# A change to a kernel

A Trainium2 kernel in raw Bass. Each change is traced through the code before it is run; then its result is given, and at the end why.

## The inputs

From the reference program:

~~~python
D_MODEL = 2048
BATCH = 1
SEQ = 256
DEPTH = 1
CHUNK = 64
D_MIX = D_MODEL
D_A = D_MIX // 2
D_B = D_MIX - D_A
GROUP_DIM = 64
N_GROUPS_A = D_A // GROUP_DIM
N_GROUPS_B = D_B // GROUP_DIM
CONV_A_WIDTH = 3
CONV_B_WIDTH = 31
D_IN = 3 * D_A + 2 * D_B
D_FF = 4 * D_MODEL
EPS = 1e-6
HEAD_DIM = 128
H_A = 4
H_B = 6
H_C = 6
N_HEADS = H_A + H_B + H_C
H_SOFT = H_B + H_C
MIX_WIDTH = N_HEADS * HEAD_DIM
N_BRANCH = 3
D_FF_2 = -(-(8 * D_MODEL) // (3 * 256)) * 256
Q_BLOCK = 128
MOBA_BLOCK = 256
MOBA_TOPK = 3
MOBA_Q_CHUNK = 32
DILATIONS = ((128, 1), (512, 4), (2048, 16))
BAND_BLOCK = 128
N_BUCKETS = 32
MAX_DISTANCE = 2048
RMS_EPS = 1e-6
NEG_INF = -1e30
_drawn_inputs = setup_inputs
def setup_inputs(seed=0):
    out = dict(first_inputs(seed))
    for name, value in second_inputs(seed + 1).items():
        if name != "x":
            out[name + "_2"] = value
    return out
def setup_inputs(seed=0):
    import zlib
    import numpy as np
    out = dict(_drawn_inputs(seed))
    spreads = {}
    factors = {'ln_b_gain': 5.358,
     'ln_b_bias': 6.458,
     'mix_post_gain': 3.519,
     'mlp_pre_gain': 4.043,
     'mlp_post_gain': 4.452,
     'g_mix_2': 8.0,
     'q_gain_2': 8.0,
     'k_gain_2': 8.0,
     'g_ffn_2': 6.31}
    for name, (base, spread) in spreads.items():
        noise = np.random.default_rng([zlib.crc32(name.encode()), seed]).standard_normal(out[name].shape)
        drawn = base * np.exp(spread * noise) if base else spread * noise
        out[name] = __import__('jax').numpy.asarray(drawn.astype(out[name].dtype))
    for name, factor in factors.items():
        out[name] = (out[name] * factor).astype(out[name].dtype)
    return out
~~~

## The kernel

This version passes the check below. Parts that the changes do not touch are left out, as marked.

~~~python
from contextlib import ExitStack
import concourse.bass as bass
import numpy as np
from concourse import mybir
F32 = mybir.dt.float32
F32R = mybir.dt.float32r
U16 = mybir.dt.uint16
ACT = mybir.ActivationFunctionType
ALU = mybir.AluOpType
AX = mybir.AxisListType
P = 128
D = 2048
S = 256
TT = S // P
W = 512
NCH = D // W
RING = 4
KS = 2
KT = D // P
SPU = KT // KS
# ... lines 21 to 29 left out
FF1 = 4 * D
FF2 = 5632
NH = 16
H_STICK, H_BLOCK, H_DIL = 4, 6, 6
H_SOFT = H_BLOCK + H_DIL
QSCALE = float(P) ** -0.5
LINE = 384
G_MIXPRE, G_MLPPRE, G_MIX2, G_FFN2 = 0, 16, 32, 48
G_CBIAS, G_LNG, G_LNB, G_CONVA = 64, 72, 80, 88
G_CONVB = 112
G_QG, G_KG = 360, 372
U_IN, U_OUT, U_MLP, U_QK, U_V, U_G0, U_B0, U_J, U_OUT2, U_FF = 0, 10, 14, 46, 54, 58, 61, 64, 82, 86
G_IN, G_OUT, G_MLP, G_QK, G_V, G_G0, G_B0, G_J, G_OUT2, G_FF = 0, 80, 112, 368, 432, 464, 488, 496, 592, 624
# ... lines 43 to 52 stand in the diff
def build_program(nc, t):
    ctx = ExitStack()
    with ctx:
        base = -(-nc.sbuf_base // 32) * 32
        ctx.enter_context(nc.sbuf_tensor("arena", [P, 207 * 256], F32))
        def at(name, kb, shape, dt=F32):
            return nc.alloc_sbuf_tensor_at(name, shape, dt, offset=base + int(kb * 1024))
        def ps(name, shape):
            return ctx.enter_context(nc.psum_tensor(name, shape, F32))
        def sem(name):
            return ctx.enter_context(nc.semaphore(name))
        raw = at("raw", 0, [P, RING, KS, W])
        w_hi = at("w_hi", 16, [P, RING, KS, W], F32R)
# ... lines 66 to 76 left out
        yt = at("yt", 120, [P, 2, 2, S])
        wide = at("wide", 112, [P, TT, NCH, W])
        fold = at("fold", 124, [P, 4, S])
        vv = at("vv", 112, [P, TT, D])
        h = at("h", 128, [P, TT, NCH, W])
        gT = at("gT", 144, [P, CT, K_B - 1 + S])
        sq = at("sq", 144, [P, CT, S])
        cvT = at("cvT", 153.5, [P, CT, K_A - 1 + S])
        convb = at("convb", 162, [P, CT, S])
        dg = at("dg", 170, [P, TT, P])
        yb = at("yb", 153.5, [P, CT, S])
        tap_sum = [at("tap_sum0", 88, [P, 4, S]), at("tap_sum1", 92, [P, 4, S]),
                   at("tap_sum2", 104, [P, 4, S]), at("tap_sum3", 108, [P, 4, S])]
# ... lines 90 to 96 stand in the diff
        qkT = at("qkT", 144, [P, 2 * NH, S])
        m_hi = at("m_hi", 144, [P, KT, S], F32R)
        m_lo = at("m_lo", 160, [P, KT, S], F32R)
        gain = at("gain", 176, [P, D])
        gate = at("gate", 176, [P, 3, TT, W])
        ev = at("ev", 188, [P, 2, TT, W])
        zz = at("zz", 196, [P, TT, W])
        bias = at("bias", 188, [P, 2, S])
        cnt = at("cnt", 190, [P, 3 * P])
        past = at("past", 191.5, [P, S])
        tri = at("tri", 192.5, [P, P])
        x0 = at("x0", 193, [P, 3 * P])
        x1 = at("x1", 194.5, [P, 3 * P])
# ... lines 110 to 121 left out
        qkg = at("qkg", 206.125, [P, 2 * NH])
# ... lines 123 to 132 left out
        tp = ps("tp", [P, 2, W])
        sc = ps("sc", [P, W])
        po = ps("po", [P, W])
        turn_banks = ((tp[:, 0, :], tp[:, 1, :]), (sc[:, :], po[:, :]))
# ... lines 137 to 141 left out
        turned = sem("turned")
        split_hi = sem("split_hi")
        split_lo = sem("split_lo")
        took = sem("took")
        z_ready = sem("z_ready")
        planes_ready = sem("planes_ready")
        planes_turned = sem("planes_turned")
        join_done = sem("join_done")
# ... lines 150 to 159 left out
        consts_in = sem("consts_in")
# ... lines 161 to 168 left out
        rs_ok = sem("rs_ok")
# ... lines 170 to 183 left out
        qpool = sem("qpool")
# ... lines 185 to 206 left out
        for n in range(NH + 1):
# ... lines 208 to 213 left out
            if n < H_STICK:
                for stage in ("abs", "exp", "log"):
                    n_act += 1
                    att_act_at[stage, n] = n_act
                for stage, ops in (("min", 1), ("logb", 1), ("log1", 1), ("masked", 2)):
                    n_dve += ops
                    att_dve_at[stage, n] = n_dve
            elif n < NH:
# ... lines 222 to 224 left out
                for stage, ops in (("logits", 2), ("max", 2), ("neg", 1), *counted, ("recip", 1),
                                   ("prob", 2)):
                    n_dve += ops
                    att_dve_at[stage, n] = n_dve
        def att_points(u, i):
            slot = (u - U_V) * SPU + i
# ... lines 231 to 238 left out
        def _(sp):
# ... lines 240 to 246 left out
            def turn_planes(n, stage):
                for tk in range(TT):
                    sp.wait_ge(planes_ready, 2 * n + tk + 1)
                    sp.dma_start(
                        planesT[stage].rearrange("p t k s -> p (t k) s")[:, :, tk * P:(tk + 1) * P],
                        planes[stage][:, tk].rearrange("p t c -> p (t c)"), transpose=True
                    ).then_inc(planes_turned, 16)
# ... lines 254 to 274 left out
            with sp.Fori(0, NCH // 2) as j:
                src = w_out[:, :, bass.ds(sp.snap(j * (2 * W)), 2 * W)]
                for i in range(2 * SPU):
                    part, unit, s = i // SPU, i // RING % 2, i % RING
                    load(i, G_OUT + j * (2 * SPU) + i,
                         src[:, ks(part * RING + s), unit * W:(unit + 1) * W])
            for b in range(FF1 // D):
                g = G_MLP + b * (2 * NCH * SPU)
                for v in range(2 * NCH):
                    if 0 <= v - 2 < NCH:
                        turn_planes(X_MLP + b * NCH + v - 2, "ff")
                    for s in range(SPU):
                        c0 = v % NCH * W
                        src = (w_up[:, ks(s), b * D + c0:b * D + c0 + W] if v < NCH
                               else w_down[:, b * KT + KS * s:b * KT + KS * s + KS, c0:c0 + W])
# ... lines 290 to 297 stand in the diff
                    g = G_G0 + b * SPU + s
                    load(g, g, w_in2[:, ks(s), (3 + b) * D:(3 + b) * D + W])
            for s in range(SPU):
                load(s, G_B0 + s, w_br[:, ks(s), 0:W])
            for j in range(1, NCH):
                g = G_J - 4 * SPU + j * (4 * SPU)
                for b in range(3):
                    for s in range(SPU):
                        if (b, s) == (1, 1):
                            turn_planes(X_M + j - 1, "mix")
                        c0 = (3 + b) * D + j * W
                        load(s, g + (b * SPU + s), w_in2[:, ks(s), c0:c0 + W])
                for s in range(SPU):
                    load(s, g + (3 * SPU + s), w_br[:, ks(s), j * W:(j + 1) * W])
            for j in range(NCH):
                for s in range(SPU):
                    if (j, s) == (1, 1):
                        turn_planes(X_M + 3, "mix")
                    if j > 1 and s == 0:
                        turn_planes(X_N3 + j - 2, "mix")
                    load(s, G_OUT2 + j * SPU + s, w_out2[:, ks(s), j * W:(j + 1) * W])
            for b in range(2):
                g = G_FF + b * (3 * NCH * SPU)
                for v in range(3 * NCH):
                    if b == 0 and v < 2:
                        turn_planes(X_N3 + 2 + v, "mix")
                    if v % 2 and 3 <= v < 2 * NCH + 3:
                        turn_planes(X_FF + b * NCH + (v - 3) // 2, "ff")
# ... lines 326 to 333 left out
            for j in range(6):
                if j in (3, 5):
                    turn_planes(X_FF + 2 * NCH + (j - 3) // 2, "ff")
# ... lines 337 to 349 left out
        def _(pe):
# ... lines 351 to 369 left out
            def turn(src, need, free=None, banks=turn_banks[0]):
                pe.wait_ge(*need)
                for g in range(2):
                    if free is not None:
                        pe.wait_ge(free[0], free[1] + g)
                    for k in range(2):
                        for tk in range(TT):
                            c = (2 * g + k) * P
                            tr = nc.tensor.transpose(
                                banks[g][:, (2 * k + tk) * P:(2 * k + tk + 1) * P],
                                src[:, tk, c:c + P], ident[:, :])
                    tr.then_inc(turned, 1)
# ... lines 382 to 392 left out
            def turn_residual(g, u, need, split0):
                keep_up(u, 21 if u == U_MLP else 27)
                for c in range(NCH):
                    free = (split_lo, split0 + 2 * c - 3) if c > 1 else None
                    turn(h[:, :, c, :], need[c], free, turn_banks[c % 2])
# ... lines 398 to 406 left out
            def in_product(u):
                if u in (2, 4, 6, 8):
                    i = u // 2
                    turn(zz, (z_ready, i), (took, 2 * i - 3) if i > 1 else None)
                elif u in (9, 10):
                    turn(ev[:, u % 2 ^ 1], (evacuated, u), (took, 7) if u == 9 else (ya, 1))
# ... lines 413 to 456 left out
                        continue
                    slots(gj, u + j, 0, SPU, a_hi, a_lo, pair=j % 2)
                for j in range(NCH):
                    gj = g + (NCH + j) * SPU
                    split0 = sp_ if j == 0 else None
                    slots(gj, u + (NCH + j), 0, SPU, b_hi, b_lo, split0=split0, pair=j % 2)
            mlp_block(0, True)
            for b in range(1, FF1 // D):
                mlp_block(b, False)
            turn_residual(G_QK, U_QK, [(h_ready, NCH + c + 1) for c in range(NCH)], S_N2)
            pe.wait_ge(split_lo, S_N2 + SPU)
            for i in range(NCH):
                for p_ in range(2):
# ... lines 470 to 483 stand in the diff
                        mm = nc.tensor.matmul(sc[:, S:S + P], k_of(n)[:, P:S], q_of(n)[:, P:S],
                                              start=True, stop=True)
                    else:
                        nc.tensor.matmul(sc[:, 0:S], q_of(n)[:, P:S], k_of(n), start=True, stop=True)
                        mm = nc.tensor.matmul(sc[:, S:S + P], q_of(n)[:, 0:P], k_of(n)[:, 0:P],
                                              start=True, stop=True)
                    mm.then_inc(scored, 1)
                m = n - 1
                if 0 <= m < H_STICK:
                    if m == 0:
                        pe.wait_ge(consts_in, 48)
                    pe.wait_ge(att_dve, att_dve_at["masked", m])
                    after = tp[:, m % 2, :]
# ... lines 497 to 499 left out
                    nc.tensor.matmul(after[:, S:S + P], tri[:, :], x2[:, S:S + P], start=True,
                                     stop=True).then_inc(turned, 1)
                elif H_STICK <= m < NH:
                    pe.wait_ge(att_dve, att_dve_at["prob", m])
                    for to, frm in ((0, S), (P, 0), (S, P)):
                        tr = nc.tensor.transpose(tp[:, m % 2, to:to + P], x2[:, frm:frm + P],
                                                 ident[:, :])
                    tr.then_inc(turned, 1)
                m = n - 2
                if m >= 0:
                    if m % 4 == 0:
                        pe.wait_ge(evacuated, U_V + m // 4 + 1)
                    if m < H_STICK:
                        pe.wait_ge(att_dve, att_dve_at["weight", m])
                    else:
                        pe.wait_ge(took, K_ATT + m - H_STICK + 1)
# ... lines 516 to 520 left out
            for u in range(U_V, U_B0):
                g = G_V + (u - U_V) * SPU
                for s in range(SPU - 2 if u == U_V else 0, SPU):
# ... lines 524 to 542 left out
            def ff_block(b, pairs, down_slots):
# ... lines 544 to 549 left out
                for j in range(NCH):
# ... lines 551 to 553 left out
                    if j == 0 and b == 2:
                        turn(zz, (z_ready, z + pairs))
# ... lines 556 to 560 left out
        def _(act):
            def ticks(g0, s_from, s_to, ring0=0):
                for s in range(s_from, s_to):
                    ring = (ring0 + s) % RING
                    if isinstance(g0, int):
                        act.wait_ge(landed[ring], 16 * ((g0 + s) // RING + 1))
                        if g0 + s >= RING:
                            act.wait_ge(slot_used, g0 + s - RING + 1)
                    else:
                        act.wait_ge(landed[ring], g0 * 4 + 16 * (s // RING + 1))
                        act.wait_ge(slot_used, g0 + (s - RING + 1))
                    nc.scalar.activation(w_hi[:, ring], raw[:, ring], ACT.Copy).then_inc(hi_ready, 1)
            def evacuate(pair, used, dst, n=None, func=ACT.Copy):
                act.wait_ge(slot_used, used)
                if n is None:
                    nc.scalar.activation(dst, acc[:, pair], func).then_inc(evacuated, 1)
                    return
                for tk in range(TT):
                    a_ = nc.scalar.activation(dst[:, tk], acc[:, pair, tk], func,
                                              scale=rs[:, n, tk:tk + 1])
                a_.then_inc(evacuated, 1)
            def split(turned0, dst, k0, gain0=None, banks=turn_banks[0]):
                for g in range(2):
                    act.wait_ge(turned, turned0 + (g + 1))
                    if gain0 is None:
                        nc.scalar.activation(dst[:, bass.ds(k0 + 2 * g, 2), :].rearrange(
                            "p k s -> p (k s)"), banks[g], ACT.Copy).then_inc(split_hi, 1)
                        continue
                    for k in range(2):
                        kt = k0 + 2 * g + k
                        a_ = nc.scalar.activation(dst[:, kt, :], banks[g][:, k * S:(k + 1) * S],
                                                  ACT.Copy,
                                                  scale=cols[:, gain0 + kt:gain0 + kt + 1])
                    a_.then_inc(split_hi, 1)
            def join_planes(n, stage, free):
                act.wait_ge(planes_turned, 32 * (n + 1))
                act.wait_ge(*free)
                for q in range(2):
                    nc.scalar.activation(
                        joined[stage][:, 2 * q:2 * q + 2, :].rearrange("p k s -> p (k s)").bitcast(
                            U16).rearrange("p (s t) -> p t s", t=2),
                        planesT[stage][:, :, 2 * q:2 * q + 2, :].rearrange("p t k s -> p t (k s)"),
                        ACT.Copy).then_inc(join_done, 1)
            def round_joined(n, stage, dst, k0, gain0=None):
                for q in range(2):
                    act.wait_ge(join_done, 2 * n + q + 1)
                    if gain0 is None:
                        nc.scalar.activation(dst[:, bass.ds(k0 + 2 * q, 2), :],
                                             joined[stage][:, 2 * q:2 * q + 2, :], ACT.Copy
                                             ).then_inc(split_hi, 1)
                        continue
                    for k in (2 * q, 2 * q + 1):
                        a_ = nc.scalar.activation(dst[:, k0 + k, :], joined[stage][:, k, :],
                                                  ACT.Copy,
                                                  scale=cols[:, gain0 + k0 + k:gain0 + k0 + k + 1])
                    a_.then_inc(split_hi, 1)
# ... lines 617 to 624 left out
            nc.scalar.activation(den[:, :], half[:, :], ACT.Copy)
            act.wait_ge(pre_in, 16)
            def xt_hi(s):
                act.wait_ge(xt_in[s], 16)
                for kt in (KS * s, KS * s + 1):
                    a_ = nc.scalar.activation(a_hi[:, kt, :], xt[:, kt, :], ACT.Copy,
                                              scale=cols[:, G_MIXPRE + kt:G_MIXPRE + kt + 1])
                a_.then_inc(split_hi, 1)
# ... lines 633 to 639 left out
            def scale_taps():
                for i, (half_, k) in enumerate(SCALED):
                    act.wait_ge(took, 2 * half_ + 2)
                    p_ = i // 2
                    if i % 2 == 0:
                        dst = tap_sum[p_ % SUM_RING]
                        if p_ >= SUM_RING:
                            act.wait_ge(pair_added, p_ - SUM_RING + 1)
                    else:
                        dst = tap_add[p_ % ADD_RING]
                        if p_ >= ADD_RING:
                            before = p_ - ADD_RING
                            act.wait_ge(pair_sum[before % SUM_RING], 16 * (before // SUM_RING + 1))
                    for q in range(4):
                        c = 4 * half_ + q
                        a_ = nc.scalar.activation(dst[:, q, :], gT[:, c, k:k + S],
                                                  ACT.Copy, scale=tap_weight(c, k))
                        if q == 3:
                            a_.then_inc(conv_scaled, 1)
                        yield
            taps = scale_taps()
            def evacuate_in(u):
                if u == 0:
                    act.wait_ge(rs_ok, 1)
                if u in (2, 4, 6, 8):
                    act.wait_ge(z_ready, u // 2)
                gates = u in (1, 3)
                evacuate(u % 2, G_IN + (u + 1) * SPU, ev[:, u % 2], 0, ACT.Sigmoid if gates else ACT.Copy)
            def take_product(i):
# ... lines 669 to 671 left out
                for g in range(2):
                    act.wait_ge(turned, T_IN + 2 * i + g + 1)
                    nc.scalar.activation(dst[:, c0 + 2 * g:c0 + 2 * g + 2, pad:pad + S],
                                         tp[:, g, :].rearrange("p (c s) -> p c s", c=2),
                                         ACT.Copy).then_inc(took, 1)
            for u in range(10):
# ... lines 678 to 709 left out
                if u >= 8:
                    for g in range(2):
                        act.wait_ge(ya, 2 * (u - 8) + g + 1)
                        k0 = 4 * (u - 8) + 2 * g
                        nc.scalar.activation(b_hi[:, k0:k0 + 2, :], yt[:, g], ACT.Copy
                                             ).then_inc(split_hi, 1)
            ticks(G_OUT, RING + 1, RING + 2)
            for c in range(CT):
                if c % 4 == 0:
                    act.wait_ge(ln_dve, 6 + c // 4)
                nc.scalar.activation(yb[:, c, :], convb[:, c, :], ACT.Silu,
                                     scale=cols[:, G_LNG + c:G_LNG + c + 1],
                                     bias=cols[:, G_LNB + c:G_LNB + c + 1]).then_inc(ln_act, 1)
                if c % 2:
                    act.wait_ge(ln_act, 2 + c + 1)
                    nc.scalar.activation(b_hi[:, CT + c - 1:CT + c + 1, :], yb[:, c - 1:c + 1, :],
                                         ACT.Copy).then_inc(split_hi, 1)
                if c % 4 == 3:
                    ticks(G_OUT, RING + 2 + c // 4, RING + 3 + c // 4)
            for j in range(NCH):
# ... lines 730 to 738 left out
                evacuate(j % 2, g + (3 + j % 2) * RING, ev[:, j % 2])
                act.wait_ge(evacuated, U_OUT + j + 1)
                squares(1, j, ev[:, j % 2], 8 + 2 * j)
# ... lines 742 to 749 left out
            residual(2, G_MLP, T_N1, G_MLPPRE, 16)
            def mlp_block(b, last=False):
                g = G_MLP + b * (2 * NCH * SPU)
                def unit_ticks(v, s_from, s_to):
                    if 1 <= v <= NCH:
                        ticks(g, RING + v * SPU, RING + v * SPU + 3)
                        n = X_MLP + b * NCH + (v - 1)
                        join_planes(n, "ff", (split_lo, S_MLP + b * (2 * NCH) + 2 * (v - 1)))
                        round_joined(n, "ff", b_hi, 4 * (v - 1))
                        s_from = 3
                    ticks(g, RING + v * SPU + s_from, RING + v * SPU + s_to)
                for j in range(NCH):
                    first = isinstance(b, int) and b + j == 0
                    unit_ticks(j, RING if first else 0, SPU)
                    act.wait_ge(rs_ok, 3)
                    act.wait_ge(z_ready, b * NCH + (4 + j))
                    act.wait_ge(ev_read, b * NCH + 4)
                    evacuate(j % 2, g + (j + 1) * SPU, ev[:, j % 2], 2)
                for j in range(NCH):
                    unit_ticks(NCH + j, 0, SPU - (last and j == NCH - 1))
                    act.wait_ge(z_ready, b * NCH + 8)
                    act.wait_ge(ev_read, b * NCH + (4 + j))
                    evacuate(j % 2, g + (NCH + j + 1) * SPU, ev[:, j % 2])
                    act.wait_ge(ev_read, b * NCH + (4 + j + 1))
                    squares(3, j, wide[:, :, j], b * (2 * NCH) + (24 + 2 * j))
            mlp_block(0)
            with act.Fori(1, FF1 // D - 1) as b:
# ... lines 777 to 801 stand in the diff
                    nc.scalar.activation(x0[:, :], x0[:, :], ACT.Exp).then_inc(att_act, 1)
                elif H_STICK < n <= NH:
                    act.wait_ge(turned, T_ATT + n)
                    act.wait_ge(valued, n - 1)
                    nc.scalar.activation(pT[:, :], tp[:, (n - 1) % 2, 0:3 * P], ACT.Copy
                                         ).then_inc(took, 1)
                if n >= 2:
                    act.wait_ge(valued, n - 1)
                    nc.scalar.activation(b_hi[:, n - 2, :], po[:, 0:S], ACT.Copy).then_inc(split_hi, 1)
                if n < H_STICK:
                    act.wait_ge(scored, n + 1)
                    if n:
                        act.wait_ge(att_dve, att_dve_at["weight", n - 1])
                    nc.scalar.activation(x0[:, :], sc[:, 0:3 * P], ACT.Abs, scale=QSCALE
                                         ).then_inc(att_act, 1)
                    act.wait_ge(att_act, att_act_at["abs", n])
                    nc.scalar.activation(x0[:, :], x0[:, :], ACT.Exp, scale=-1.0).then_inc(att_act, 1)
                    act.wait_ge(att_act, att_act_at["exp", n])
                    nc.scalar.activation(x0[:, :], x0[:, :], ACT.Ln, bias=1.0).then_inc(att_act, 1)
                elif n < NH:
                    act.wait_ge(att_dve, att_dve_at["neg", n])
                    for i, (a_, b_) in enumerate(((0, S), (S, 3 * P))):
                        own = n < H_STICK + H_BLOCK
                        e_ = nc.scalar.activation(x1[:, a_:b_], x0[:, a_:b_], ACT.Exp,
                                                  bias=nmx[:, i:i + 1],
                                                  accum_out=den[:, i:i + 1] if own else None)
                    e_.then_inc(att_act, 1)
            for u in range(U_V, U_B0):
# ... lines 830 to 837 stand in the diff
                if j < NCH:
                    evacuate(u % 2, g + SPU, vv[:, :, j * W:(j + 1) * W], 4)
                else:
                    evacuate(u % 2, g + SPU, gate[:, j - NCH], 4)
            def merge(g, mstep0, z0, pair0):
                s0 = 0
                for b, n in enumerate(BR_SLOTS):
                    ticks(g, RING + s0, RING + s0 + n)
                    s0 += n
                    act.wait_ge(z_ready, z0)
                    if b == 2:
                        act.wait_ge(mstep, mstep0 + 1)
                    p_ = (pair0 + b) % 2
                    evacuate(p_, g + s0, ev[:, p_])
# ... lines 852 to 855 left out
            with act.Fori(1, NCH) as j:
                g = G_J - 4 * SPU + j * (4 * SPU)
                for b in range(3):
                    ticks(g, RING + b * SPU, RING + b * SPU + 3)
                    if b == 0:
                        join_planes(X_M - 1 + j, "mix", (split_lo, S_M - 2 + j * 2))
                        round_joined(X_M - 1 + j, "mix", m_hi, j * 4 - 4)
                    ticks(g, RING + b * SPU + 3, RING + (b + 1) * SPU)
                    act.wait_ge(z_ready, j + 28)
                    evacuate(b % 2, g + (b + 1) * SPU, gate[:, b], 4, ACT.Sigmoid)
                merge(g + 3 * SPU, j * 4, j + 28, 1)
            def turn_mid(c):
                join_planes(X_N3 + c, "mix", (split_lo, S_M + 8 + 2 * c))
                round_joined(X_N3 + c, "mix", a_hi, 4 * c, G_FFN2)
                squares(5, c, h[:, :, c], 64 + 2 * c)
            for j in range(NCH):
                g = G_OUT2 + j * SPU
                ticks(g, RING, RING + 3)
                if j == 0:
                    join_planes(X_M + 3, "mix", (split_lo, S_M + 6))
                    round_joined(X_M + 3, "mix", m_hi, 12)
# ... lines 877 to 879 left out
                act.wait_ge(z_ready, 32)
                if j > 1:
                    act.wait_ge(h_ready, 2 * NCH + j - 1)
                evacuate(j % 2, g + SPU, ev[:, j % 2])
            def ff_block(g, b, pairs, down_slots, last):
                z, r = 32 + b * NCH, 4 + 16 + b * NCH
                def join(n):
                    join_planes(X_FF + b * NCH + n, "ff",
                                (split_lo, S_FF + b * (2 * NCH) + 2 * n))
                    round_joined(X_FF + b * NCH + n, "ff", b_hi, 4 * n)
                for j in range(2 * pairs):
# ... lines 891 to 896 left out
                    act.wait_ge(rs_ok, 6)
                    if j % 2 == 0:
                        act.wait_ge(z_ready, z + j // 2)
                        act.wait_ge(ev_read, r)
                    evacuate(j % 2, g + (j + 1) * SPU, ev[:, j % 2], 5,
                             ACT.Copy if j % 2 else ACT.Silu)
                if last:
                    split(T_FF, b_hi, 4 * (pairs - 1))
                s0 = 2 * pairs * SPU
                for j in range(NCH):
# ... lines 907 to 914 left out
                    act.wait_ge(z_ready, z + pairs)
# ... lines 916 to 920 left out
                    evacuate(j % 2, g + s0, ev[:, j % 2])
# ... lines 922 to 925 left out
        def _(dve):
# ... lines 927 to 931 left out
            def ticks(g0, s_from, s_to):
                for s in range(s_from, s_to):
                    tick(g0, s)
            def split(split0, hi, lo, k0, gain0=None, banks=turn_banks[0]):
                for g in range(2):
                    dve.wait_ge(split_hi, split0 + (g + 1))
                    if gain0 is None:
                        hi_, lo_ = (x[:, bass.ds(k0 + 2 * g, 2), :].rearrange("p k s -> p (k s)")
# ... lines 940 to 950 left out
            def part_planes(stage, src, ready):
                dve.wait_ge(*ready)
                for tk in range(TT):
                    nc.vector.tensor_copy(planes[stage][:, tk], src[:, tk].bitcast(U16).rearrange(
                        "p (c t) -> p t c", t=2)).then_inc(planes_ready, 1)
            def split_joined(split0, stage, hi, lo, k0, gain0=None):
                for q in range(2):
                    dve.wait_ge(split_hi, split0 + (q + 1))
                    if gain0 is None:
                        nc.vector.tensor_tensor(lo[:, bass.ds(k0 + 2 * q, 2), :],
                                                joined[stage][:, 2 * q:2 * q + 2, :],
                                                hi[:, bass.ds(k0 + 2 * q, 2), :].bitcast(F32),
                                                ALU.subtract).then_inc(split_lo, 1)
                        continue
                    for k in (2 * q, 2 * q + 1):
                        v = nc.vector.scalar_tensor_tensor(
                            lo[:, k0 + k, :], joined[stage][:, k, :],
# ... lines 968 to 976 left out
            nc.vector.memset(qkg[:, :], 1.0).then_inc(step0, 1)
# ... lines 978 to 992 left out
            def taps_direct():
                for half_ in range(2):
                    dve.wait_ge(took, 2 * half_ + 2)
# ... lines 996 to 1010 left out
            def taps_short(half_):
                dve.wait_ge(took, 4 + 2 * half_ + 2)
# ... lines 1013 to 1026 left out
            def add_pair(p_):
                half_ = p_ // HALF_PAIRS
                dve.wait_ge(conv[half_], direct_done[half_])
                if p_:
                    dve.wait_ge(pair_added, p_)
                dve.wait_ge(pair_sum[p_ % SUM_RING], 16 * (p_ // SUM_RING + 1))
                part = convb[:, 4 * half_:4 * half_ + 4, :]
                nc.vector.tensor_tensor(part, part, tap_sum[p_ % SUM_RING][:, :, :], ALU.add
                                        ).then_inc(pair_added, 1)
                pairs_done[0] = p_ + 1
# ... lines 1037 to 1059 left out
            def in_gated(u):
                dve.wait_ge(evacuated, u + 1)
                if u > 1:
                    dve.wait_ge(turned, T_IN + u - 1)
                nc.vector.tensor_tensor(zz[:, :, :], ev[:, 0], ev[:, 1], ALU.mult
                                        ).then_inc(z_ready, 1)
            for u in range(10):
                for s in range(0 if u else RING, SPU):
                    if u == 9 and s == 5:
                        for p_ in range(pairs_done[0], PAIRS):
                            add_pair(p_)
# ... lines 1071 to 1090 left out
                if u == 1:
                    dve.wait_ge(cols_in, 16)
                    dve.wait_ge(step0, 1)
                    nc.vector.tensor_copy(qkg[:, H_STICK:NH], cols[:, G_QG:G_QG + H_SOFT]
                                          ).then_inc(step0, 1)
                    nc.vector.tensor_copy(qkg[:, NH + H_STICK:2 * NH], cols[:, G_KG:G_KG + H_SOFT]
# ... lines 1097 to 1100 left out
                if u >= 8:
                    for g in range(2):
                        dve.wait_ge(turned, T_IN + u + (u - 8) + g + 1)
# ... lines 1104 to 1108 left out
                        nc.vector.tensor_tensor(
                            yt[:, g], tp[:, g, :].rearrange("p (c s) -> p c s", c=2),
# ... lines 1111 to 1139 left out
            for j in range(NCH):
# ... lines 1141 to 1147 left out
                nc.vector.tensor_tensor(wide[:, :, j], ev[:, j % 2], row, ALU.mult
# ... lines 1149 to 1153 left out
            def residual(n, g, split0, gain0, gain_too):
                dve.wait_ge(rs_ok, n + 1)
# ... lines 1156 to 1177 left out
            def mlp_block(b, last=False):
                g, u = G_MLP + b * (2 * NCH * SPU), U_MLP + b * (2 * NCH)
                def unit_ticks(v, s_from, s_to):
                    if 1 <= v <= NCH:
                        ticks(g, RING + v * SPU, RING + v * SPU + 3)
                        split_joined(S_MLP + b * (2 * NCH) + 2 * (v - 1), "ff", b_hi, b_lo,
# ... lines 1184 to 1186 left out
                for j in range(NCH):
# ... lines 1188 to 1190 left out
                    if first:
                        dve.wait_ge(turned, T_N1)
                    else:
                        dve.wait_ge(planes_ready, 2 * X_MLP + b * (2 * NCH) + 2 * j)
                    nc.vector.scalar_tensor_tensor(zz[:, :, :], ev[:, j % 2], 0.0, ev[:, j % 2],
                                                   ALU.max, ALU.mult).then_inc(z_ready, 1)
                    part_planes("ff", zz, (z_ready, b * NCH + (4 + j + 1)))
                if isinstance(b, int) and b == 0:
                    dve.wait_ge(wide_zero, 1)
                for j in range(NCH):
# ... lines 1201 to 1205 left out
                    dve.wait_ge(squared, b * (2 * NCH) + (18 + 2 * j))
                    nc.vector.tensor_tensor(wide[:, :, j], wide[:, :, j], ev[:, j % 2], ALU.add
                                            ).then_inc(ev_read, 1)
            mlp_block(0)
            with dve.Fori(1, FF1 // D - 1) as b:
                mlp_block(b)
            dve.wait_ge(gain2_in, 16)
            mlp_block(FF1 // D - 1, True)
            mean_square(3, 56)
            residual(3, G_QK, S_N2, G_MIX2, True)
            mean_square(4, 64)
            with dve.Fori(0, NCH) as i:
                for p_ in range(2):
# ... lines 1219 to 1225 stand in the diff
                                            ).then_inc(qstep, 1)
                    dve.wait_ge(qstep, v0 + 1)
                    nc.vector.reduce_sum(qss[:, :], heads, AX.X).then_inc(qstep, 1)
                    dve.wait_ge(qstep, v0 + 2)
                    nc.vector.tensor_scalar(qms[:, :], qss[:, :], 1.0 / P, EPS, ALU.mult, ALU.add
                                            ).then_inc(qstep, 1)
                    tick(g, SPU + RING)
                    dve.wait_ge(qpool, i * 2 + (p_ + 1))
# ... lines 1234 to 1240 stand in the diff
                    v.then_inc(att_dve, 1)
                def behind(stage, m):
                    dve.wait_ge(att_dve, att_dve_at[stage, m])
                parts = ((0, S), (S, 3 * P))
                if n == 0:
                    dve.wait_ge(consts_in, 48)
                if 1 <= n <= H_STICK:
                    dve.wait_ge(turned, T_ATT + n)
                    step(nc.vector.tensor_tensor(x0[:, :], x1[:, :], tp[:, (n - 1) % 2, 0:3 * P],
                                                 ALU.add))
                if n >= 2:
                    dve.wait_ge(split_hi, S_O + n - 1)
                    nc.vector.tensor_tensor(b_lo[:, n - 2, :], po[:, 0:S],
                                            b_hi[:, n - 2, :].bitcast(F32), ALU.subtract
                                            ).then_inc(split_lo, 1)
                if 1 <= n <= H_STICK:
# ... lines 1257 to 1259 left out
                    for a_, b_ in parts:
                        step(nc.vector.tensor_tensor(pT[:, a_:b_], x0[:, a_:b_], past[:, 0:b_ - a_],
                                                     ALU.mult))
                if n < H_STICK:
# ... lines 1264 to 1273 left out
                    for a_, b_ in parts:
                        step(nc.vector.tensor_tensor(x2[:, a_:b_], x2[:, a_:b_], past[:, 0:b_ - a_],
                                                     ALU.mult))
                elif n < NH:
# ... lines 1278 to 1283 left out
                    for (a_, b_), tab in zip(parts, (bias_, bias_[:, P:S])):
                        step(nc.vector.scalar_tensor_tensor(x0[:, a_:b_], sc[:, a_:b_], QSCALE, tab,
                                                            ALU.mult, ALU.add))
                    behind("logits", n)
                    for i, (a_, b_) in enumerate(parts):
                        step(nc.vector.reduce_max(mx[:, i:i + 1], x0[:, a_:b_], AX.X))
# ... lines 1290 to 1292 left out
                    if m >= H_BLOCK:
                        for i, (a_, b_) in enumerate(parts):
                            step(nc.vector.scalar_tensor_tensor(
                                x1[:, a_:b_], x1[:, a_:b_], 1.0, cnt[:, a_:b_], ALU.mult, ALU.mult,
# ... lines 1297 to 1300 left out
                    dve.wait_ge(turned, T_ATT + n)
                    for i, (a_, b_) in enumerate(parts):
                        step(nc.vector.tensor_scalar(x2[:, a_:b_], x1[:, a_:b_], rden[:, i:i + 1],
                                                     None, ALU.mult))
            for u in range(U_V, U_B0):
                for s in range(RING if u == U_V else 0, SPU):
                    tick(G_V + (u - U_V) * SPU, RING + s)
                    for n in att_points(u, s):
                        attend(n)
            def merge(g, u, mstep0, pair0, j):
                s0 = 0
                for b, n in enumerate(BR_SLOTS):
                    ticks(g, RING + s0, RING + s0 + n)
                    s0 += n
                    e_ = ev[:, (pair0 + b) % 2]
                    dve.wait_ge(evacuated, u + (b + 1))
                    if b == 0:
                        dve.wait_ge(planes_ready, j * 2 + 2 * X_M)
                        nc.vector.tensor_tensor(zz[:, :, :], gate[:, b], e_, ALU.mult
# ... lines 1320 to 1323 left out
                    v = nc.vector.tensor_tensor(zz[:, :, :], zz[:, :, :], e_, ALU.add)
                    v.then_inc(*((z_ready, 1) if b == 2 else (mstep, 1)))
                part_planes("mix", zz, (z_ready, j + 29))
            dve.wait_ge(gated, 3)
            merge(G_B0, U_B0, 0, U_B0 % 2, 0)
            with dve.Fori(1, NCH) as j:
                g, u = G_J - 4 * SPU + j * (4 * SPU), U_J - 6 + j * 6
                for b in range(3):
                    ticks(g, RING + b * SPU, RING + b * SPU + 3)
                    if b == 0:
                        split_joined(S_M - 2 + j * 2, "mix", m_hi, m_lo, j * 4 - 4)
                    ticks(g, RING + b * SPU + 3, RING + (b + 1) * SPU)
                merge(g + 3 * SPU, u + 3, j * 4, 1, j)
            for j in range(NCH):
                g = G_OUT2 + j * SPU
                ticks(g, RING, RING + 3)
                if j == 0:
                    split_joined(S_M + 6, "mix", m_hi, m_lo, 12)
                else:
                    split_joined(S_N3 + 2 * j - 2, "mix", a_hi, a_lo, 4 * j - 4, G_FFN2)
                ticks(g, RING + 3, RING + SPU)
                dve.wait_ge(evacuated, U_OUT2 + j + 1)
                nc.vector.tensor_tensor(h[:, :, j], h[:, :, j], ev[:, j % 2], ALU.add
                                        ).then_inc(h_ready, 1)
                part_planes("mix", h[:, :, j], (h_ready, 2 * NCH + j + 1))
            def ff_block(g, u, b, pairs, down_slots, last):
                def lo_of(n):
                    split_joined(S_FF + b * (2 * NCH) + 2 * n, "ff", b_hi, b_lo, 4 * n)
                for j in range(2 * pairs):
                    ticks(g, RING + j * SPU, RING + j * SPU + 3)
                    if b == 0 and j == 0:
                        split_joined(S_N3 + 6, "mix", a_hi, a_lo, 12, G_FFN2)
# ... lines 1356 to 1366 left out
                    dve.wait_ge(planes_ready, 2 * X_FF + b * (2 * NCH) + (j - 1))
                    nc.vector.tensor_tensor(zz[:, :, :], ev[:, 0], ev[:, 1], ALU.mult
                                            ).then_inc(z_ready, 1)
                    if last and j == 2 * pairs - 1:
                        split(S_FF + b * (2 * NCH) + (j - 1), b_hi, b_lo, 2 * (j - 1))
                    else:
                        part_planes("ff", zz, (z_ready, b * NCH + (32 + j // 2 + 1)))
# ... lines 1374 to 1376 left out
                for j in range(NCH):
# ... lines 1378 to 1386 left out
                    if last:
                        dve.wait_ge(folded, j + 1)
                        nc.vector.tensor_tensor(h[:, :, j], h[:, :, j], ev[:, j % 2], ALU.add
                                                ).then_inc(h_ready, 1)
                    else:
                        nc.vector.tensor_tensor(wide[:, :, j], wide[:, :, j], ev[:, j % 2], ALU.add
# ... lines 1393 to 1397 left out
        def _(pool):
# ... lines 1399 to 1406 left out
            def root(n):
                pool.wait_ge(ssum, 2 * n + 2)
                nc.gpsimd.tensor_tensor(rs[:, n, :], ms[:, n, :], half[:, :], ALU.pow
                                        ).then_inc(rs_ok, 1)
# ... lines 1411 to 1413 left out
            pool.dma_start(gain[:, :], bass.AP(t["mix_post_gain"].tensor, 0, [[0, P], [1, D]])
                           ).then_inc(gain1_in, 16)
            for p_ in range(PAIRS):
                pool.wait_ge(conv_scaled, 2 * p_ + 2)
                pool.dma_start(tap_sum[p_ % SUM_RING][:, :, :], tap_add[p_ % ADD_RING][:, :, :],
                               accum_op=ALU.add).then_inc(pair_sum[p_ % SUM_RING], 16)
# ... lines 1420 to 1424 left out
            pool.dma_start(gain[:, :], bass.AP(t["mlp_post_gain"].tensor, 0, [[0, P], [1, D]])
                           ).then_inc(gain2_in, 16)
            root(2)
            for m in range(H_SOFT):
                pool.wait_ge(evacuated, U_MLP + m + 2)
                pool.wait_ge(line_out, 16 * (m + 1))
                pool.dma_start(t["skew_dram"][m], line_dram[m].unsqueeze(0).to_broadcast([P, LINE])
                               ).then_inc(line_out, 16)
            root(3)
            root(4)
            with pool.Fori(0, NCH) as i:
                for p_ in range(2):
                    pool.wait_ge(qstep, i * 6 + (NCH + 3 * p_ + 3))
                    nc.gpsimd.tensor_tensor(
# ... lines 1439 to 1445 stand in the diff
            pool.wait_ge(line_out, 16 * (H_SOFT + 1))
            for m in range(H_SOFT):
                if m >= 2:
                    pool.wait_ge(att_dve, att_dve_at["logits", H_STICK + m - 2])
                src = bass.AP(t["skew_dram"].tensor, m * P * LINE + P - 1, [[LINE - 1, P], [1, S]])
                pool.dma_start(bias[:, m % 2, :], src).then_inc(bias_in[m % 2], 16)
            root(5)
            pool.wait_ge(split_lo, S_N3 + 8)
            nc.gpsimd.memset(wide[:, :, :, :], 0.0).then_inc(wide_zero, 1)
def tables():
    dist = 255 - np.arange(LINE)
    d = np.maximum(dist, 1).astype(np.float64)
    far = np.minimum(16 + np.floor(np.log(d / 16) / np.log(2048 / 16) * 16).astype(np.int64), 31)
# ... lines 1459 to 1496 left out
~~~

## The check

Each version is built for the chip and then run in the instruction-level simulator with its race detector on. The run must end, and the outputs must be finite and agree with the reference within bounds. A version can fail by a data race, a semaphore race, a deadlock, NaN or inf, wrong values, a read of memory that it has not written, or a refusal by the build. The simulator fills memory that was never written with NaN and refuses most reads of bytes that still belong to an earlier tile.

## Change 1, to the kernel above

~~~diff
--- before.py
+++ after.py
@@ -43,10 +43,10 @@
 G_FF3 = G_FF + 192
 G_DN3 = G_FF3 + 48
 G_END = G_DN3 + 24
-T_IN, T_N1, T_N2, T_ATT, T_FF = 0, 12, 20, 28, 44
+T_IN, T_N1, T_N2, T_QK, T_ATT, T_FF = 0, 12, 20, 28, 44, 60
 S_X, S_YA, S_YB, S_N1, S_MLP, S_N2, S_O, S_M, S_N3, S_FF = 0, 8, 12, 16, 24, 56, 64, 80, 88, 96
 K_QK, K_ATT = 8, 24
-X_MLP, X_QK, X_M, X_N3, X_FF = 0, 16, 24, 28, 32
+X_MLP, X_M, X_N3, X_FF = 0, 16, 20, 24
 IN_COLS = [3 * D_A, 4 * D_A, 3 * D_A + W, 4 * D_A + W, D_A, 2 * D_A, D_A + W, 2 * D_A + W, 0, W]
 ATT_SLOTS = (7, 11, 15, 18, 22, 25, 27, 30, 32, 35, 37, 39, 42, 44, 47, 49, 52, 54)
 BR_SLOTS = (H_STICK // KS, H_BLOCK // KS, H_DIL // KS)
@@ -90,7 +90,7 @@
         tap_add = [at("tap_add0", 124, [P, 4, S]), at("tap_add1", 171, [P, 4, S]),
                    at("tap_add2", 184, [P, 4, S])]
         planes, planesT, joined = {}, {}, {}
-        for stage, kb in (("ff", 144), ("qk", 176), ("mix", 112)):
+        for stage, kb in (("ff", 144), ("mix", 112)):
             planes[stage] = at(f"planes_{stage}", kb, [P, TT, 2, W], U16)
             planesT[stage] = at(f"planesT_{stage}", kb + 4, [P, 2, 4, S], U16)
             joined[stage] = at(f"joined_{stage}", kb + 8, [P, 4, S])
@@ -290,8 +290,6 @@
                         load(s, g + v * SPU + s, src)
             for v in range(3 * NCH):
                 for s in range(SPU):
-                    if s == 1 and 2 <= v < 2 * NCH + 2:
-                        turn_planes(X_QK + v - 2, "qk")
                     load(s, G_QK + v * SPU + s, w_in2[:, ks(s), v * W:(v + 1) * W])
             for b in range(3):
                 for s in range(SPU):
@@ -470,14 +468,16 @@
                     g, u = G_QK + i * (2 * SPU) + p_ * SPU, U_QK + i * 2 + p_
                     slots(g, u, SPU - 2, SPU, a_hi, a_lo, pair=p_)
                     slots(g + SPU, u + 1, 0, SPU - 2, a_hi, a_lo, pair=p_ ^ 1)
+                    turn(zz, (z_ready, i * 2 + (21 + p_)), (took, i * 4 + (K_QK + 2 * p_ - 1)))
             def q_of(n):
                 return qkT[:, n, :]
             def k_of(n):
                 return qkT[:, NH + n, :]
             def attend(n):
                 if n < NH:
-                    pe.wait_ge(took, K_QK + 2 * (NCH + n // 4) + n % 4 // 2 + 1)
-                    if n:
+                    if n == 0:
+                        pe.wait_ge(took, K_QK + 16)
+                    else:
                         pe.wait_ge(att_dve, att_dve_at["log1" if n <= H_STICK else "logits", n - 1])
                     if n < H_STICK:
                         nc.tensor.matmul(sc[:, 0:S], k_of(n)[:, 0:P], q_of(n), start=True, stop=True)
@@ -777,25 +777,22 @@
                 mlp_block(b)
             mlp_block(FF1 // D - 1, True)
             residual(4, G_QK, T_N2, G_MIX2, 56)
-            def turn_heads(v):
-                join_planes(X_QK + v, "qk", (took, K_QK + 2 * v))
-                for q in range(2):
-                    act.wait_ge(join_done, 2 * (X_QK + v) + q + 1)
-                    for k in range(2):
-                        head = 4 * v + 2 * q + k
-                        a_ = nc.scalar.activation(qkT[:, head, :], joined["qk"][:, 2 * q + k, :],
-                                                  ACT.Copy, scale=qkg[:, head:head + 1])
-                    a_.then_inc(took, 1)
-            for v in range(2 * NCH):
-                g = G_QK + v * SPU
-                ticks(g, SPU, SPU + 2)
-                if v:
-                    turn_heads(v - 1)
-                ticks(g, SPU + 2, SPU + RING)
-                act.wait_ge(rs_ok, 5)
-                act.wait_ge(z_ready, 20 + v)
-                evacuate(v % 2, g + SPU, ev[:, v % 2], 4)
-                ticks(g, SPU + RING, 2 * SPU)
+            with act.Fori(0, NCH) as i:
+                for p_ in range(2):
+                    g = G_QK + i * (2 * SPU) + p_ * SPU
+                    ticks(g, SPU, SPU + RING)
+                    act.wait_ge(rs_ok, 5)
+                    act.wait_ge(z_ready, i * 2 + (20 + p_))
+                    evacuate(p_, g + SPU, ev[:, p_], 4)
+                    ticks(g, SPU + RING, 2 * SPU)
+                    for q in range(2):
+                        act.wait_ge(turned, T_QK + 2 * p_ + q + 1 + i * 4)
+                        for k in range(2):
+                            head = i * 8 + (4 * p_ + 2 * q + k)
+                            a_ = nc.scalar.activation(
+                                qkT[:, bass.ds(head, 1), :].rearrange("p k s -> p (k s)"),
+                                tp[:, q, k * S:(k + 1) * S], ACT.Copy, scale=qkg[:, bass.ds(head, 1)])
+                        a_.then_inc(took, 1)
             def attend(n):
                 if 1 <= n <= H_STICK:
                     act.wait_ge(att_dve, att_dve_at["sum", n - 1])
@@ -830,8 +827,6 @@
                 g = G_V + (u - U_V) * SPU
                 for s in range(RING if u == U_V else 0, SPU):
                     ticks(g, RING + s, RING + s + 1)
-                    if (u, s) == (U_V, RING + 1):
-                        turn_heads(2 * NCH - 1)
                     for n in att_points(u, s):
                         attend(n)
                 j = u - U_V
@@ -1219,7 +1214,7 @@
                     g = G_QK + i * (2 * SPU) + p_ * SPU
                     ticks(g, SPU, SPU + RING)
                     dve.wait_ge(evacuated, U_QK + p_ + 1 + i * 2)
-                    dve.wait_ge(planes_ready, i * 4 + (2 * X_QK + 2 * p_))
+                    dve.wait_ge(turned, T_QK + 2 * p_ + i * 4)
                     heads = zz.rearrange("p t (g d) -> p (t g) d", d=P)
                     v0 = i * 6 + (NCH + 3 * p_)
                     nc.vector.tensor_tensor(zz[:, :, :], ev[:, p_], ev[:, p_], ALU.mult
@@ -1234,7 +1229,6 @@
                     nc.vector.tensor_tensor(heads, ev[:, p_].rearrange("p t (g d) -> p (t g) d", d=P),
                                             qrs[:, :].unsqueeze(2).to_broadcast([P, 8, P]), ALU.mult
                                             ).then_inc(z_ready, 1)
-                    part_planes("qk", zz, (z_ready, i * 2 + (21 + p_)))
                     ticks(g, SPU + RING + 1, 2 * SPU)
             def attend(n):
                 def step(v):
@@ -1439,7 +1433,7 @@
                         qrs[:, :], qms[:, :],
                         qexp[:, bass.ds(i * 2 + p_, 1), :].rearrange("p u g -> p (u g)"),
                         ALU.pow).then_inc(qpool, 1)
-            pool.wait_ge(planes_ready, 2 * X_M)
+            pool.wait_ge(turned, T_ATT)
             pool.dma_start(cnt[:, :], t["cnt"]).then_inc(consts_in, 16)
             pool.dma_start(past[:, :], t["past"]).then_inc(consts_in, 16)
             pool.dma_start(tri[:, :], t["tri"]).then_inc(consts_in, 16)
~~~

### Trace

1. The hunks in order.
- Constants: T_QK = 28 is inserted, T_ATT moves 28→44 and T_FF 44→60. X_QK is dropped, X_M becomes 16, X_N3 20, X_FF 24.
- The "qk" planes, planesT and joined at 176 KiB are gone.
- sp: eight `turn_planes(X_QK + v - 2, "qk")` calls removed.
- attend waits on `took` for the heads only at n == 0.
- act: the unrolled loop and `turn_heads` become an `act.Fori` that copies tp into qkT with a per-head scale. The late `turn_heads(2 * NCH - 1)` is removed.
- dve: the zz guard changes from `planes_ready` to `turned`, and `part_planes("qk", ...)` is removed.
- pool: the constants' guard becomes `turned >= T_ATT`.

2. Count of `turned`. `turn` increments twice per call. The N2 residual makes four calls, 20 to 28. QK adds eight calls, 16 increments, giving 28 to 44. Attention increments once for each m = 0..15, giving 44 to 60, and T_FF is 60. ACT waits `T_QK + 2 * p_ + q + 1 + i * 4`: i=0,p=0 gives 29, 30; i=2,p=1 gives 39, 40; i=3,p=1 gives 43, 44. The counts agree.

3. Count of planes. MLP uses n = 0..15, then X_M 16..19, X_N3 20..23, then FF from 24. `turn_planes` waits `2 * n + tk + 1`, `join_planes` waits `32 * (n + 1)`, and `round_joined` waits `2 * n + q + 1`. Each producer drops exactly eight: DVE 16 increments, sp 16 DMAs, ACT 16 joins. `dve.wait_ge(planes_ready, j * 2 + 2 * X_M)` at j=0 is 32, which is the MLP's total. These three stay consistent. Any use in omitted lines cannot be checked beyond its going by name.

4. Count of `took`. The four products give 8 = K_QK. The new loop gives two per unit, 16, reaching K_ATT = 24. With v = 2i + p, PE's free wait is 7 + 2v + g. v=0 needs 7 and 8, already met. v=1 needs 9 before bank 0 and 10 before bank 1, exactly ACT's copy of each bank for v=0. v=7 needs 21 and 22. No tp bank is rewritten while ACT reads it, and PE in bank 1 beside ACT in bank 0 is not a collision by the Trainium skill's PSUM page.

5. Is tp free at v=0? N2 chunks 0 and 2 used tp, read by ACT and DVE. `pe.wait_ge(split_lo, S_N2 + SPU)` is 64, all eight N2 low splits. Each DVE split waits the matching `split_hi`, so both readers are finished. At the other end attend(0) waits `took` 24 before anything in attention writes tp. Both ends are covered.

6. Count of `z_ready`. IN gives 4, MLP 16, so 20 before QK. PE waits `i * 2 + (21 + p_)`: 21 at v=0, 26 at v=5, 28 at v=7. ACT waits 20 + v before evacuating into ev[:, p_]. The last DVE read of that half was the multiply of v-2, inside 20 + v - 1. Good.

7. Hazard on zz. DVE writes squares to zz after `turned >= 28 + 2v`. At v=1 that is 30: PE has read all of zz for v=0. At v=0 the earlier readers are MLP's `part_planes`. Those increments pass through sp's transposes, ACT's joins and `split_hi` back to DVE's `split_joined`, so they are ordered well before. Within the unit, zz squares, reduction and final product go through `qstep` and `qpool`. Later, merge(0) waits only `planes_ready` 32 on zz, which no longer covers the reader for v=7. Does anything? DVE waited `turned >= T_ATT + n` (45 and up) during attention, so PE's reads of zz ended. The suspicion closes.

8. A possible deadlock over the new mid-loop turn. At v PE runs slots g+6, g+7, then g+8..g+13, then the turn. ACT casts g+8..g+11, needing `slot_used` g+5..g+8, evacuates at g+8, then casts g+12..g+15, needing g+9..g+12. None needs the turn. DVE does ticks 8..11, the squares, tick 12, waits the pool, issues the product with `z_ready`, then ticks 13..15. Slot 13's low part comes after `z_ready` but before DVE's next `turned` wait, so PE reaches the turn. ACT then waits `turned`, copies, and moves on. PE's next slots g+14, g+15 were prepared before that wait. At v=7 the same ticks cover G_V+0..7. The V loop starts ACT at RING + RING = 8 and PE at SPU-2 = 6. No cycle. The body of `slots` and of `load` is left out; their arguments do not change.

9. Ring arithmetic in the ACT loop. g is 432 + 16i + 8p, a multiple of 4, so `g0 * 4 + 16 * (s // RING + 1)` is right: i=0, s=8 gives 1728 + 48 = 1776 = 16·111, the 111th landing on ring 0 for slot 440 (440//4 + 1 = 111). `evacuate(..., g + SPU, ...)` matches the old value.

10. Layout. PE puts columns (2g+k)·128 of token tile tk at (2k+tk)·128 in bank g. ACT takes `tp[:, q, k * S:(k + 1) * S]` for head 8i + 4p + 2q + k. Unit v=5 (i=2, p=1), q=1, k=0 gives 16 + 4 + 2 = 22 = 4·5 + 2. The old `4 * v + 2 * q + k` agrees. The largest is 24 + 7 = 31, inside 2·NH = 32, for qkT and for qkg.

11. Operand legality. The transpose takes fp32 in SBUF and writes fp32 PSUM, 512 fp32 per bank, the same `turn` as elsewhere. ACT reads 256 fp32 of PSUM and writes SBUF. The scale is a [P, 1] slice at a register-held column. ACT already uses `bass.ds` in its split destinations, and Pool reads `qexp` with one. The Trainium skill names a per-partition pointer scale on ACTIVATE but does not say whether its address may be held in a register. That leaves a small risk of refusal; nothing printed forbids it.

12. qkT occupies 144 to 176 KiB, over the "ff" planes at 144 to 156 KiB. First write is after `turned` 29, which follows `split_lo` 64. MLP's transposes, joins and low splits all precede that. qkg was written by DVE under `step0` long before the chain through `z_ready` to PE and ACT. The region 176 to 188 loses its users; `gate` comes later and only gains room.

13. Constants over ev. cnt, past and tri at 190 to 193 KiB and bias at 188 lie in ev (188 to 196). Pool waits `turned` 44, PE's last QK transpose, which waited `z_ready` 28, DVE's last read of ev. ACT's evacuations are before that. V and gate units evacuate to vv and gate, not ev. The guard is as strong as the old one. x0 is first written by ACT after `scored` 1, itself behind `took` 24. DVE's attention starts with `consts_in` 48, also behind 44, so x2 or pT, whose addresses are left out, cannot race the transposed zz from DVE's first writes.

14. PE attention. attend(0) waits `took` 24, all 32 heads, so every later n is covered by PE order; per-n `att_dve` waits for sc remain. sc and po were last read in N2's split, covered by `split_lo` 64. ACT completes its QK loop before its V loop, so nothing awaits the removed late `turn_heads`.

15. Weighing. Counters, bank reuse, zz reuse, head layout and slot order all close. The riskiest new access is PE's transpose into tp while ACT drains the previous unit, closed by `(took, i * 4 + (K_QK + 2 * p_ - 1))` with `free[1] + g`. What remains is the register-addressed scale and the omitted lines. The change is expected to pass.

Verdict before the run: it passes the check (chance of passing: 88 in 100).

### Result

The version passed the check. It also gave the right result on a Trainium2 chip.

## Why change 1 passed

A near version failed with a data race:

~~~text
RaceCondition: Single-core race (core 0)
READ(ev_91) without proper synchronization with prior op WRITE(tri_96) that updates consts_in to 48, but this READ only waited on consts_in >= 0. The prior op is SDMA packets on SWDGE queue 0 (qPoolDynamic) engines 0,1,2,3,4,5,6,7,8,9,10,11,12,13,14,15 (#37 on engine 0).
Prior Instruction I-21564 :  PL DMACopy out=[dt.float32@tri_96_set:[[128, 128], [1, 128]]] in=[dt.float32@tri_dram_set:[[128, 128], [1, 128]]] queue=qPoolDynamic mode=Copy oob_is_err=True cce_op=AluOpType.bypass single_packet=False ant_dge_precooked=False  update:S[consts_in]+=16
[cut]
~~~

From that version to this one:

~~~diff
--- before.py
+++ after.py
@@ -1434,5 +1434,5 @@
                         qexp[:, bass.ds(i * 2 + p_, 1), :].rearrange("p u g -> p (u g)"),
                         ALU.pow).then_inc(qpool, 1)
-            pool.wait_ge(planes_ready, 2 * X_M)
+            pool.wait_ge(turned, T_ATT)
             pool.dma_start(cnt[:, :], t["cnt"]).then_inc(consts_in, 16)
             pool.dma_start(past[:, :], t["past"]).then_inc(consts_in, 16)
~~~

The near version broke at Pool's guard before the loads of `cnt`, `past` and `tri`. They lie at 190 to 193 KiB, inside `ev` (188 to 196 KiB).

In the kernel before the change, `2 * X_M` was 48, and DVE reached it only after `part_planes("qk", ...)` on the last product. With those calls gone, `2 * X_M` is 32, which the MLP alone reaches. Pool's loop still holds it to `qstep` 28, which the last write of `qms` raises, and then its last `qrs`. DVE's last product, which reads `ev[:, 1]` at 192 to 196 KiB, waits for that `qrs`, so nothing orders it against the DMAs that Pool starts next.

The near version had that stale wait. Its message names `READ(ev_91)` against `WRITE(tri_96)`, and `tri` sits at 192.5 to 193 KiB. The reader's instruction is cut, so DVE's product of the last unit is the likely one.

`pool.wait_ge(turned, T_ATT)` restores the order. `turned` reaches 44 only after PE's last QK turn, and that turn waits `z_ready` 28, which the last product raises. The rule comes from the code's chain and the message: an overwrite issued by another engine needs a wait that follows the reader's completion. This version also ran correctly on the chip.

The trace in hindsight. Step 13 decided it: it traced 44 through `z_ready` 28 to DVE's last read of `ev`, the chain that the near version lacked. Step 15 ranked the tp reuse as riskiest; that is closed too, but the near run broke at the constants.

Step 9 is false in "g is 432 + 16i + 8p": `G_QK` is 368, and 432 is `G_V`. Its example "1728 + 48 = 1776", the 111th landing for slot 440, should be 1472 + 48 = 1520 = 16·95, the 95th landing on ring 0 for slot 376. The multiple-of-4 argument survives.

Step 11's doubt over a register-addressed scale is settled: the build accepted it. Step 8 rested on the left-out bodies of `slots` and `load`. Step 13 did not need the unseen addresses of `x2` and `pT`, since DVE's first attention writes come behind `consts_in` 48.

To carry over. When a change removes increments and lowers the constant that other engines wait on, check each remaining wait on that semaphore for the buffer reads it also protected, and confirm that its replacement follows the last of them.
